# Neighborhood attention plus gated linear attention mixer, followed by mixture of experts

A Trainium2 kernel in raw Bass, and a series of changes to it. Each change is traced through the code, then its result is given.

The kernel projects 512 normalised tokens in 25 matmul units, which rotate over PSUM banks and are counted by unit_done and unit_evicted. Gated linear attention runs over chunks of 64 tokens, while neighborhood attention runs over 16 units (4 head pairs by 4 column blocks) that pass through four probs buffers, each unit being scored, exponentiated, scaled, transposed and multiplied by na_v. The slots of na_v hold value tokens by features: act writes the even slots from PSUM, and dve fills the odd slots from halves of their even neighbours in v_between. The output projection, a router and 32 experts fed from a ring of weight buffers follow. Each engine has its own instruction stream, and explicit semaphores such as p_scaled, pT_done and v_vec order one engine against another.

## The inputs

The reference program's inputs, by name, type and shape:

~~~text
x: float32 [1, 512, 1024]
norm_mix_g: float32 [1, 1024]
w_in: float32 [1, 1024, 3104]
w_g2_f: float32 [1, 16, 256]
b_g_f: float32 [1, 256]
w_g2_b: float32 [1, 16, 256]
b_g_b: float32 [1, 256]
gla_norm_g: float32 [1, 128]
rpb: float32 [1, 8, 15, 31]
w_out: float32 [1, 1024, 1024]
norm_ffn_g: float32 [1, 1024]
w_grp: float32 [1, 1024, 4]
b_grp: float32 [1, 4]
w_exp: float32 [1, 1024, 32]
b_exp: float32 [1, 32]
w_gate: float32 [1, 32, 1024, 512]
w_up: float32 [1, 32, 1024, 512]
w_down: float32 [1, 32, 512, 1024]
final_norm_g: float32 [1024]
~~~

## The kernel

This version passes the check below. Parts that the changes do not touch are left out, as marked.

~~~python
from contextlib import ExitStack
import concourse.bass as bass
from concourse import mybir
ALU = mybir.AluOpType
ACT = mybir.ActivationFunctionType
AX = mybir.AxisListType
F32 = mybir.dt.float32
BF16 = mybir.dt.bfloat16
U32 = mybir.dt.uint32
I32 = mybir.dt.int32
P = 128
D = 1024
T = 512
TT = T // P
KC = D // P
GRID_W = 64
ROWS = T // GRID_W
WIN_W = 16
NA_HEADS, NA_DIM = 8, 64
PAIRS = NA_HEADS // 2
BLK_W = P // ROWS
BLOCKS = GRID_W // BLK_W
KEY_W = 2 * BLK_W
NKEY = KEY_W * ROWS
KEY_START = [min(max(b * BLK_W - WIN_W // 2, 0), GRID_W - KEY_W) for b in range(BLOCKS)]
BIAS_VAR = [0, 1, 1, 2]
RPB_H, RPB_W = 2 * ROWS - 1, 2 * WIN_W - 1
RPB_RUN = RPB_W * (ROWS - 1) + KEY_W + WIN_W
RPB_PAD = WIN_W
GLA_HEADS, DK, DV = 4, 64, 128
CHUNK = 64
NCH = T // CHUNK
HP = GLA_HEADS // 2
RANK = 16
GROUPS, PER_GROUP = 4, 8
EXPERTS = GROUPS * PER_GROUP
FF = 512
FC = FF // P
SLOTS = 64
RING = 3
UNITS = 10
SETS = 4
LAST = EXPERTS - 1
PIECES = 4
EPS = 1e-6
NEG = -1e30
LOWEST = -3e38
UNIT_BANKS = 2
GV_UNITS = range(5, 9)
GR_FIRST = range(9, 9 + UNIT_BANKS)
GLA_BANK = [0] * 6 + [2, 3]
POOL_TILES = 2
Y_BANK = [7, 1]
IN_NQ, IN_NK, IN_NV, IN_GQK, IN_GV, IN_GR, IN_LR = 0, 512, 1024, 1536, 2048, 2560, 3072
def unit_bank(n):
    return 2 + n - GV_UNITS[0] if n in GV_UNITS else n % UNIT_BANKS
def ff_chunk(k):
    return slice(256 * (k // 2) + k % 2, 256 * (k // 2) + 256, 2)
def words(kib):
    return int(kib * 256)
def mixer_and_moe(nc, x, rpb, w_in, w_g2, b_g, gla_g, g_mix, w_out, g_ffn, g_ffn_T, w_r, b_r, w_gate, w_up, w_down, g_fin,
                  c_small, c_mask, c_scan, c_tok, out, limit=SLOTS):
    with ExitStack() as ctx:
        arena = ctx.enter_context(nc.sbuf_tensor("arena", [P, words(219)], F32))
        pbank = [ctx.enter_context(nc.psum_tensor(f"bank{i}", [P, 512], F32)) for i in range(8)]
        upper_b = ctx.enter_context(nc.sbuf_tensor("upper_b", [P, P], BF16))
        ones_b = ctx.enter_context(nc.sbuf_tensor("ones_b", [P, P], BF16))
        both_b = ctx.enter_context(nc.sbuf_tensor("both_b", [P, TT, EXPERTS], BF16))
        y_tok = nc.dram_tensor("y_tok", [2 * T * 2, D // 2], F32).ap()
        def sem(name):
            return ctx.enter_context(nc.semaphore(name))
        def at(kib, *shape):
            n = 1
            for s in shape:
                n *= s
            v = arena[:, words(kib):words(kib) + n]
            if len(shape) == 2:
                return v.rearrange("p (a b) -> p a b", b=shape[1])
            if len(shape) == 3:
                return v.rearrange("p (a b c) -> p a b c", b=shape[1], c=shape[2])
            return v
        hT = at(0, KC, T)
        w_buf = [at(16, KC, 512), at(32, KC, 512)]
        bias = at(48, NA_HEADS, 3, NKEY)
        na_v = at(72, 2 * BLOCKS - 1, 512)
        gz = at(78, 4, T)
        r_exp = at(78, TT, 512)
# ... lines 88 to 104 left out
        scan_keep = at(140, T)
        probs = [at(134 + 2 * i, 2, NKEY) for i in range(4)]
        hT2 = [at(136 + 4 * i, KC, P) for i in range(2)]
        rest2 = [at(128 + 4 * i, KC, P) for i in range(2)]
# ... lines 109 to 122 left out
        st = at(195, 16, P)
        mask = at(203, 3, NKEY)
        w_lr = at(206, KC, 2 * RANK)
        gfb = at(128, D)
# ... lines 127 to 129 left out
        def take(n):
            v = small[:, pos[0]:pos[0] + n]
            pos[0] += n
            return v
# ... lines 134 to 139 left out
        oss, oroot, orstd = (take(16).rearrange("p (t h) -> p t h", t=TT) for _ in range(3))
        nmax, psum_, rsum = (take(32).rearrange("p (u h) -> p u h", h=2) for _ in range(3))
        ssq2, root2, rstd2 = take(TT), take(TT), take(TT)
        ssq3, root3, rstd3 = take(TT), take(TT), take(TT)
# ... lines 144 to 148 left out
        def rtake(*shape):
            n = 1
            for s in shape:
                n *= s
            v = rt[:, rpos[0]:rpos[0] + n]
            rpos[0] += n
            assert rpos[0] <= 768
            if len(shape) == 2:
                v = v.rearrange("p (a b) -> p a b", b=shape[1])
            return v
# ... lines 159 to 175 left out
        def gate_unit(e):
            return at(unit_kib[3 * e % UNITS], KC, FF)
        def up_unit(e):
            return at(unit_kib[(3 * e + 1) % UNITS], KC, FF)
        def wrapped(e):
            return 3 * e % UNITS == UNITS - 1
        def gate_and_up(e, k, cols):
            gate = gate_unit(e)[:, k, cols]
            step = words(unit_kib[(3 * e + 1) % UNITS] - unit_kib[3 * e % UNITS])
            return bass.AP(gate.tensor, gate.offset, [gate.ap[0], [step, 2], gate.ap[-1]])
        def down_unit(e):
            return at(unit_kib[(3 * e + 2) % UNITS], FC, D)
# ... lines 188 to 268 left out
        def x1_by_chunk(t):
            return x1[:, t].rearrange("p (q k) -> p k q", k=KC)
# ... lines 271 to 276 left out
        def _(sp):
# ... lines 278 to 291 left out
            sp.dma_start(scan_keep, c_scan).then_inc(late_in, 16)
            sp.dma_start(gla_gb, gla_g.broadcast_to((P, DV))).then_inc(late_in, 16)
            sp.dma_start(b_r_sb, b_r.broadcast_to((P, GROUPS + EXPERTS))).then_inc(late_in, 16)
            sp.dma_start(tok_c, c_tok).then_inc(late_in, 16)
            for g in range(3, 7):
                sp.wait_ge(unit_done, 1 + 4 * (g - 2))
                sp.dma_start(w_buf[groups[g][1]], win_d[:, :, groups[g][2]:groups[g][2] + 512]).then_inc(win_in[g], 16)
            sp.wait_ge(state_done, NCH - 1)
# ... lines 300 to 306 left out
            def flat(w):
                return w.rearrange("p k f -> p (k f)")
            def load_g(e):
                sp.dma_start(flat(gate_unit(e)), flat(wg_d[e])).then_inc(wg_in[e % SETS], 16)
            def load_u(e):
                sp.dma_start(flat(up_unit(e)), flat(wu_d[e])).then_inc(wu_in[e % SETS], 16)
            def load_d(e):
                sp.dma_start(down_unit(e).rearrange("p (h c) d -> p h (c d)", h=2), wd_d[e]).then_inc(wd_in[e % SETS], 16)
            sp.wait_ge(unit_done, 25)
            load_g(0)
            load_u(0)
# ... lines 318 to 351 left out
            sp.wait_ge(d_done, EXPERTS - 2)
            sp.dma_start(gfb, g_fin.broadcast_to((P, D))).then_inc(gf_in, 16)
            for k in range(2):
                for s in range(RING):
# ... lines 356 to 378 left out
        def _(pe):
            pe.wait_ge(small_in, 16)
            for t in range(TT):
                pe.wait_ge(xs_done, t + 1)
                for k in range(KC):
                    m = pe.transpose(pbank[k][:, t * P:(t + 1) * P], xs[:, t, k * P:(k + 1) * P], ident)
                    if t == TT - 1:
                        m.then_inc(xT_done, 1)
            count = [0]
            def unit(lhs, rhs):
                n = count[0]
                if n in GV_UNITS:
                    pe.wait_ge(z_done, n - GV_UNITS[0] + 1)
                elif n in GR_FIRST:
                    pe.wait_ge(unit_evicted, n - len(GV_UNITS) - UNIT_BANKS + 1)
                elif n >= UNIT_BANKS:
                    pe.wait_ge(unit_evicted, n - UNIT_BANKS + 1)
                for k in range(KC):
                    m = pe.matmul(pbank[unit_bank(n)][:], lhs(k), rhs(k), start=(k == 0), stop=(k == KC - 1))
                m.then_inc(unit_done, 1)
                count[0] += 1
            def weights_stationary(g, m):
                w = w_buf[groups[g][1]]
                unit(lambda k: w[:, k, m * P:(m + 1) * P], lambda k: hT[:, k])
            def tokens_stationary(g, t):
                w = w_buf[groups[g][1]]
                unit(lambda k: hT[:, k, t * P:(t + 1) * P], lambda k: w[:, k])
            def columns_stationary(g, b):
                w = w_buf[groups[g][1]]
                unit(lambda k: hT_cols[:, k, b * P:(b + 1) * P], lambda k: w[:, k])
            pe.wait_ge(win_in[0], 16)
            for k in range(KC):
                j = 32 * (k % 4)
                pe.wait_ge(hT_act if k % 2 else hT_vec, k // 2 + 1)
                m = pe.matmul(pbank[0][j:j + 32], w_lr[:, k], hT[:, k], start=(k < 4), stop=(k >= 4))
            m.then_inc(unit_done, 1)
            count[0] += 1
            pe.wait_ge(win_in[1], 16)
            weights_stationary(1, 0)
            pe.wait_ge(unit_evicted, 1)
            pe.wait_ge(consts_in, 48)
            for m in range(4):
                pe.matmul(pbank[2 + m][:], gE[:, 0, m * P:(m + 1) * P], lr,
                          start=True, stop=True).then_inc(gates_done, 1)
            for m in range(1, 4):
                weights_stationary(1, m)
            for g in (2, 3):
                pe.wait_ge(win_in[g], 16)
                for t in range(TT):
                    tokens_stationary(g, t)
            pe.wait_ge(k_dec_done, 1)
            for m in range(4):
                if m >= 2:
                    pe.wait_ge(k_rows_done, m - 1)
                for t in range(TT):
                    mm = pe.transpose(pbank[6 + m % 2][:, t * P:(t + 1) * P], k_dec[:, m, t * P:(t + 1) * P], ident)
                mm.then_inc(kT_done, 1)
            pe.wait_ge(q_rel_done, 1)
            pe.wait_ge(k_rel_done, 1)
            def scores(d):
                for j in range(NCH // 2):
                    for hp in range(HP):
                        for n in (2 * j, 2 * j + 1):
                            for par in range(2):
                                rows = slice(64 * par, 64 * par + 64)
                                c = (hp * (NCH // 2) + j) * CHUNK
                                mm = pe.matmul(pbank[2 + 2 * d + par][64 * (n % 2):64 * (n % 2) + 64, c:c + CHUNK],
                                               k_rel[rows, 2 * d + hp, n * CHUNK:(n + 1) * CHUNK],
                                               q_rel[rows, 2 * d + hp, n * CHUNK:(n + 1) * CHUNK], start=True, stop=True)
                mm.then_inc(scores_done, 1)
# ... lines 449 to 451 left out
            for s2 in range(4):
                weights_stationary(4, s2)
                if s2 == 0:
                    pe.wait_ge(k_rows_done, 4)
# ... lines 456 to 472 left out
            for m in range(4):
                weights_stationary(5, m)
            pe.wait_ge(st_done, 4)
            pe.wait_ge(state_used, 28)
            pe.wait_ge(q_exp_done, 1)
            def o_bank(t, par):
                return pbank[2 + 2 * par + t // 2]
            def o_cols(t, hp):
                return slice((t % 2) * 256 + hp * DV, (t % 2) * 256 + (hp + 1) * DV)
            for tp in range(TT // 2):
                for t in (2 * tp, 2 * tp + 1):
                    for hp in range(HP):
                        for par in range(2):
                            h = 2 * hp + par
                            pe.matmul(o_bank(t, par)[:, o_cols(t, hp)], st[:, par * 8 + hp * 4 + t], gv[:, t, h * DV:(h + 1) * DV],
                                      start=(t == 2 * tp and hp == 0), stop=False)
                for t in (2 * tp, 2 * tp + 1):
                    for hp in range(HP):
                        for d in range(2):
                            for c in range(2):
                                n = 2 * t + c
                                if n == (0 if d == 0 else NCH - 1):
                                    continue
                                last = t == 2 * tp + 1 and hp == HP - 1 and (d == 1 or n == NCH - 1)
                                for par in range(2):
                                    rows = slice(64 * par, 64 * par + 64)
                                    mm = pe.matmul(o_bank(t, par)[64 * c:64 * c + 64, o_cols(t, hp)],
                                                   q_exp[rows, 2 * d + hp, n * CHUNK:(n + 1) * CHUNK],
                                                   s_prev[rows, 2 * d + hp, n], start=False, stop=last)
                mm.then_inc(o_done, 2)
            NU = PAIRS * BLOCKS
            def na_scores(i):
                pair, b = divmod(i, BLOCKS)
                if i >= 2:
                    pe.wait_ge(s_added, 2 * (i - 1))
                for par in range(2):
                    rows = slice(64 * par, 64 * par + 64)
                    k0 = KEY_START[b] * ROWS
                    mm = pe.matmul(pbank[2 + 2 * (i % 2) + par][:, 0:NKEY], na_q[rows, pair, b * P:(b + 1) * P],
                                   na_k[rows, pair, k0:k0 + NKEY], start=True, stop=True)
                mm.then_inc(s_done, 1)
            pe.wait_ge(win_in[6], 16)
            pe.wait_ge(cols_done, KC)
            for b in range(2):
                columns_stationary(6, b)
            pe.wait_ge(y_done, 16)
            pe.wait_ge(unit_evicted, 21)
            na_scores(0)
            na_scores(1)
            for h in range(GLA_HEADS):
                if h >= 2:
                    pe.wait_ge(yg_evicted, h - 1)
                for t in range(TT):
                    mm = pe.transpose(pbank[6 + h % 2][:, t * P:(t + 1) * P], o_rows[:, t, h * DV:(h + 1) * DV], ident)
                mm.then_inc(yg_done, 1)
            for b in range(2, 4):
                columns_stationary(6, b)
            na_scores(2)
            na_scores(3)
            pe.wait_ge(unit_evicted, 25)
            pe.wait_ge(yg_evicted, GLA_HEADS)
            def gla_share(n):
                j, part = divmod(n, 2)
                if n == 0:
                    pe.wait_ge(wog_in, 32)
                if part == 0:
                    if GLA_BANK[j]:
                        pe.wait_ge(s_added, 2 * (NU - 1))
                    elif j >= 1:
                        pe.wait_ge(og_added, j)
                t, half = divmod(j, 2)
                for k in (2 * part, 2 * part + 1):
                    mm = pe.matmul(pbank[GLA_BANK[j]][:], yT[:, KC // 2 + k, t * P:(t + 1) * P],
                                   w_og[part][:, k % 2, half * 512:(half + 1) * 512], start=(k == 0), stop=(k == KC // 2 - 1))
                if part == 1:
                    mm.then_inc(og_done, 1)
            for i in range(2, NU + 4):
                if 4 <= i < NU:
                    na_scores(i)
                if 4 <= i < NU + 2:
                    gla_share(i - 4)
                if 0 <= i - 2 < NU:
                    u = i - 2
                    pe.wait_ge(p_scaled, u + 1)
                    if u >= 1:
                        pe.wait_ge(pT_evicted, u)
                    for par in range(2):
                        for c in range(2):
                            a = 2 * par + c
                            mm = pe.transpose(pbank[6][:, a * P:(a + 1) * P],
                                              probs[u % 4][:, par, c * P:(c + 1) * P], ident)
                    mm.then_inc(pT_done, 1)
                if 0 <= i - 3 < NU:
                    u = i - 3
                    pair, b = divmod(u, BLOCKS)
                    pe.wait_ge(pT_evicted, u + 1)
                    if u in (1, 2):
                        pe.wait_ge(v_vec, 2 * u + 2)
                    if b == 0 and pair >= 2:
                        pe.wait_ge(yn_evicted, pair - 1)
                    v0 = KEY_START[b] * ROWS // 64
                    for c in range(2):
                        for par in range(2):
                            h = 2 * pair + par
                            mm = pe.matmul(pbank[Y_BANK[pair % 2]][64 * par:64 * par + 64, b * P:(b + 1) * P],
                                           na_v[:, v0 + 2 * c, h * NA_DIM:(h + 1) * NA_DIM], probsT[u % 2][:, 2 * par + c],
                                           start=(c == 0), stop=(c == 1))
                    mm.then_inc(pv_done, 1)
                if i >= NU + 2:
                    gla_share(i - 4)
            def out_proj(t, half):
                if t >= 2:
                    pe.wait_ge(x1_done, 2 * (t - 2) + half + 1)
                for k in range(KC // 2):
                    mm = pe.matmul(pbank[2 * (t % 2) + half][:], yT[:, k, t * P:(t + 1) * P],
                                   w_on[:, k, half * 512:(half + 1) * 512], start=(k == 0), stop=(k == KC // 2 - 1))
                mm.then_inc(wo_done, 1)
            def x1_T(t):
                pe.wait_ge(x1_done, 2 * (t + 1))
                if t >= 1:
                    pe.wait_ge(h2T_act, t)
                    pe.wait_ge(h2T_vec, t)
                for k in range(KC):
                    mm = pe.transpose(pbank[4 + k // 4][:, (k % 4) * P:(k % 4 + 1) * P], x1[:, t, k * P:(k + 1) * P], ident)
                mm.then_inc(h2T_done, 1)
            def router(t):
                pe.wait_ge(h2T_act, t + 1)
                pe.wait_ge(h2T_vec, t + 1)
                if t >= 2:
                    pe.wait_ge(lg_evicted, t - 1)
                for k in range(KC):
                    mm = pe.matmul(pbank[6 + t % 2][:, 0:GROUPS + EXPERTS], hT2[t % 2][:, k], wr_sb[:, k],
                                   start=(k == 0), stop=(k == KC - 1))
                mm.then_inc(lg_done, 1)
# ... lines 607 to 609 left out
            def keep_clock(n):
                for _ in range(n):
                    pe.matmul(pbank[1][:, 0:P], ident, ident, start=True, stop=True)
# ... lines 613 to 639 left out
            def pick_rows(e, t0, t1):
                if t0 == 0:
                    pe.wait_ge(picked, e + 1)
                for t in range(t0, t1):
                    for k in range(KC):
                        for i in range(3):
                            mm = pe.matmul(pbank[3][:, k * SLOTS:(k + 1) * SLOTS], h2_part[t][i][:, k], pick[e % RING][:, t],
                                           start=(t == 0 and k == 0 and i == 0), stop=(t == TT - 1 and k == KC - 1 and i == 2))
                if t1 == TT:
                    mm.then_inc(xt_done, 1)
            def gate_up(e):
# ... lines 651 to 654 left out
                for k in range(KC):
                    if e == LAST and k % (KC // PIECES) == 0:
                        pe.wait_ge(last_gu_in[k // (KC // PIECES)], 32)
                    for half in range(2):
# ... lines 659 to 662 left out
                        else:
                            pe.matmul(both[:, 0], xT[:, k], gate_unit(e)[:, k, cols], start=(k == 0), stop=False)
                            mm = pe.matmul(both[:, 1], xT[:, k], up_unit(e)[:, k, cols], start=False, stop=(k == KC - 1))
                    if e == 0 and k == KC // 2 - 1:
                        mm.then_inc(gu_half_done, 1)
                mm.then_inc(gu_done, 1)
            def hidden_T(e):
                pe.wait_ge(hid_done, e + 1)
                pe.nop(nofuse=True)
                for cc in range(2):
                    mm = pe.transpose(pbank[4][:, cc * P:(cc + 1) * P], hid[e % RING][:, cc:256:2], ident)
                mm.then_inc(ht_done, 1)
# ... lines 675 to 686 left out
            def destinations():
                pe.wait_ge(rows_split, 1)
                for k in range(2):
                    for t in range(TT):
                        for half in range(2):
                            mm = pe.matmul(pbank[7][64 * half:64 * half + 64, 0:2 * EXPERTS], by_slot[k][:, t],
                                           by_expert[k][:, t].rearrange("p a e -> p (a e)"),
                                           start=(k == 0 and t == 0), stop=(k == 1 and t == TT - 1))
                mm.then_inc(rows_summed, 1)
# ... lines 696 to 745 left out
        def _(act):
            def scaled_copy(dst, src, scale):
                return nc.scalar.activation(dst, src, ACT.Identity, scale=scale)
# ... lines 749 to 757 left out
            def gla_q_evict(n, m):
                act.wait_ge(unit_done, n + 1)
                dst = gq[:, m] if m < HP else gk[:, m - HP]
                scaled_copy(dst, pbank[n % 2][:], DK ** -0.5 if m < HP else 1.0).then_inc(unit_evicted, 1)
            def gv_evict(n, t):
                act.wait_ge(unit_done, n + 1)
                nc.scalar.copy(gv[:, t], pbank[unit_bank(n)][:]).then_inc(unit_evicted, 1)
            act.wait_ge(sumsq_done, TT)
            act.wait_ge(unit_done, 1)
            nc.scalar.copy(lr, pbank[0][:]).then_inc(unit_evicted, 1)
            gla_q_evict(1, 0)
            for m in range(4):
# ... lines 770 to 795 left out
            for t in range(TT):
                act.wait_ge(unit_done, 10 + t)
                nc.scalar.copy(rg[:, t], pbank[(9 + t) % 2][:])
                nc.scalar.activation(r_exp[:, t], pbank[(9 + t) % 2][:], ACT.Exp, scale=-1.0).then_inc(unit_evicted, 1)
            act.wait_ge(dec_done, 2)
            act.wait_ge(e4_done, 1)
# ... lines 802 to 811 left out
            for m in range(4):
                act.wait_ge(unit_done, 14 + m)
                nc.scalar.activation(na_q[:, m].rearrange("p (w r) -> p w r", r=ROWS),
                                     pbank[(13 + m) % 2][:].rearrange("p (r w) -> p w r", w=GRID_W),
                                     ACT.Identity, scale=NA_DIM ** -0.5).then_inc(unit_evicted, 1)
            act.wait_ge(k_dec_done, 1)
            for m in range(4):
                act.wait_ge(unit_done, 18 + m)
                nc.scalar.copy(na_k[:, m].rearrange("p (w r) -> p w r", r=ROWS),
                               pbank[(17 + m) % 2][:].rearrange("p (r w) -> p w r", w=GRID_W)).then_inc(unit_evicted, 1)
            def o_slice(t, h):
                hp, par = divmod(h, 2)
                c0 = (t % 2) * 256 + hp * DV
                return pbank[2 + 2 * par + t // 2][:, c0:c0 + DV]
# ... lines 826 to 832 left out
            def v_evict(b):
                act.wait_ge(unit_done, 22 + b)
                nc.scalar.copy(na_v[:, 2 * b], pbank[(21 + b) % 2][:]).then_inc(unit_evicted, 1)
            def na_exp(i):
                act.wait_ge(nmax_done, i + 1)
                for par in range(2):
                    nc.scalar.activation(probs[i % 4][:, par], probs[i % 4][:, par], ACT.Exp, bias=nmax[:, i, par:par + 1],
                                         accum_out=psum_[:, i, par:par + 1]).then_inc(exp_done, 1)
            act.wait_ge(rg_done, TT)
            v_evict(0)
# ... lines 843 to 850 left out
            NU = PAIRS * BLOCKS
# ... lines 852 to 865 left out
            def square(t):
                act.wait_ge(x1_done, 2 * (t + 1))
                nc.scalar.activation(junk2[t], x1[:, t], ACT.Square, accum_out=ssq2[:, t:t + 1]).then_inc(sumsq_done, 1)
            def square_root(t):
                act.wait_ge(ms_done, TT + t + 1)
                nc.scalar.activation(root2[:, t:t + 1], ssq2[:, t:t + 1], ACT.Sqrt).then_inc(root_done, 1)
            def x1_T_evict(t):
                act.wait_ge(h2T_done, t + 1)
                if t >= 2:
                    act.wait_ge(lg_done, t - 1)
                nc.scalar.copy(hT2[t % 2][:, 0:4].rearrange("p a b -> p (a b)"), pbank[4][:]).then_inc(h2T_act, 1)
            def hi(t, ks):
                act.wait_ge(sumsq_done, TT + t + 1)
                act.wait_ge(rstd_done, TT + t + 1)
                nc.scalar.activation(h2_part[t][0][:, ks], x1_by_chunk(t)[:, ks], ACT.Identity,
                                     scale=rstd2[:, t:t + 1]).then_inc(hi_done, 1)
            def mid(t, ks, rests):
                act.wait_ge(rest_done, rests)
                nc.scalar.copy(h2_part[t][1][:, ks], rest2[t % 2][:, ks]).then_inc(mid_done, 1)
# ... lines 885 to 910 left out
            def silu(e):
                act.wait_ge(gu_done, e + 1)
                nc.scalar.activation(hid[e % RING], pbank[e % RING][:, 0:256], ACT.Silu).then_inc(sil_done, 1)
            def hidden_T_evict(e):
                act.wait_ge(ht_done, e + 1)
                nc.scalar.copy(hidT.rearrange("p c h t -> p (c h t)"), pbank[4][:, 0:256]).then_inc(ht_evicted, 1)
# ... lines 917 to 945 left out
        def _(dve):
            def tt(out_, a, b, op):
                return nc.vector.tensor_tensor(out_, a, b, op)
            for t in range(TT):
                dve.wait_ge(sumsq_done, t + 1)
                nc.vector.tensor_scalar(ssq[:, t:t + 1], ssq[:, t:t + 1], 1.0 / D, EPS, ALU.mult, ALU.add).then_inc(ms_done, 1)
                dve.wait_ge(root_done, t + 1)
                nc.vector.reciprocal(rstd[:, t:t + 1], root[:, t:t + 1]).then_inc(rstd_done, 1)
                dve.wait_ge(rstd_done, t + 1)
                nc.vector.tensor_scalar(xs[:, t], x1[:, t], rstd[:, t:t + 1], None, ALU.mult).then_inc(xs_done, 1)
# ... lines 956 to 971 left out
            def spread(v, d, i):
                return v[:, d * half:(d + 1) * half, i:i + 1].broadcast_to((P, half, CHUNK))
            for d in range(2):
                ref = CHUNK // 2 - 1 if d == 0 else CHUNK // 2
                tt(gd_n[:, d * half:(d + 1) * half], gb_n[:, d * half:(d + 1) * half], spread(gb_n, d, ref),
                   ALU.subtract).then_inc(d1_done, 1)
            def per_dir(v):
                return v.rearrange("p (d m) t -> p d (m t)", d=2)
            def same_dirs(v):
                return v.rearrange("p m t -> p (m t)").unsqueeze(1).broadcast_to((P, 2, HP * T))
            dve.wait_ge(e12_done, 1)
            dve.wait_ge(unit_evicted, 3)
            dve.wait_ge(xT_done, KC)
            tt(per_dir(q_rel), per_dir(gE), same_dirs(gq), ALU.mult).then_inc(q_rel_done, 1)
# ... lines 986 to 991 left out
            for t in range(TT):
                dve.wait_ge(unit_evicted, 10 + t)
                nc.vector.tensor_scalar(r_exp[:, t], r_exp[:, t], 1.0, None, ALU.add).then_inc(r_step, 1)
                dve.wait_ge(r_step, 3 * t + 1)
                nc.vector.reciprocal(r_exp[:, t], r_exp[:, t]).then_inc(r_step, 1)
                dve.wait_ge(r_step, 3 * t + 2)
                tt(rg[:, t], rg[:, t], r_exp[:, t], ALU.mult).then_inc(r_step, 1)
                dve.wait_ge(r_step, 3 * t + 3)
                gain = gla_gb.unsqueeze(1).broadcast_to((P, GLA_HEADS, DV))
                rv = rg[:, t].rearrange("p (h v) -> p h v", v=DV)
                tt(rv, rv, gain, ALU.mult).then_inc(rg_done, 1)
            dve.wait_ge(sb_copied, 4)
            for par in range(2):
                for c in range(2):
                    cm = causal[64 * c:64 * c + 64].bitcast(U32).unsqueeze(1).broadcast_to((64, 8, CHUNK))
                    nc.vector.copy_predicated(st[64 * c:64 * c + 64, par * 8:par * 8 + 8, 64 * c:64 * c + 64], cm,
                                              pbank[2 + par][64 * c:64 * c + 64, :].rearrange("p (a i) -> p a i", i=CHUNK)
                                              ).then_inc(st_done, 1)
            dve.wait_ge(rg_done, TT)
            for s in range(NCH - 1):
                dve.wait_ge(state_done, min(s // 2 * 2 + 2, NCH - 1))
                if s:
                    dve.wait_ge(state_used, 4 * s)
                for d in range(2):
                    n, nxt = (s, s + 1) if d == 0 else (NCH - 1 - s, NCH - 2 - s)
                    for hp in range(HP):
                        m = 2 * d + hp
                        new = pbank[6 + n % 2][:, d * 256 + hp * DV:d * 256 + (hp + 1) * DV]
                        if s == 0:
                            nc.vector.tensor_copy(s_prev[:, m, nxt], new).then_inc(state_used, 1)
                        else:
                            nc.vector.scalar_tensor_tensor(s_prev[:, m, nxt], s_prev[:, m, n], dec[:, m, n:n + 1], new,
                                                           ALU.mult, ALU.add).then_inc(state_used, 1)
            dve.wait_ge(oss_done, 16)
            nc.vector.tensor_scalar(oss, oss, 1.0 / DV, EPS, ALU.mult, ALU.add).then_inc(oms_done, 1)
            dve.wait_ge(oroot_done, 1)
            nc.vector.reciprocal(orstd, oroot).then_inc(orstd_done, 1)
            dve.wait_ge(orstd_done, 1)
            for t in range(TT):
                for h in range(GLA_HEADS):
                    hp, par = divmod(h, 2)
                    c0 = (t % 2) * 256 + hp * DV
                    nc.vector.scalar_tensor_tensor(o_rows[:, t, h * DV:(h + 1) * DV],
                                                   pbank[2 + 2 * par + t // 2][:, c0:c0 + DV], orstd[:, t, h:h + 1],
                                                   rg[:, t, h * DV:(h + 1) * DV], ALU.mult, ALU.mult).then_inc(y_done, 1)
            def v_between(b):
                dve.wait_ge(unit_evicted, 22 + b)
                if b > 0:
                    nc.vector.tensor_copy(na_v[64:128, 2 * b - 1], na_v[0:64, 2 * b]).then_inc(v_vec, 1)
                if b < BLOCKS - 1:
                    nc.vector.tensor_copy(na_v[0:64, 2 * b + 1], na_v[64:128, 2 * b]).then_inc(v_vec, 1)
            v_between(0)
            v_between(1)
            NU = PAIRS * BLOCKS
            nc.vector.tensor_copy(upper_b[:], upper).then_inc(router_ready, 1)
            nc.vector.memset(ones_b[:], 1.0).then_inc(router_ready, 1)
            dve.wait_ge(g2_in, 48)
            tt(wr_sb, wr_sb, gffn.unsqueeze(2).broadcast_to((P, KC, GROUPS + EXPERTS)), ALU.mult).then_inc(router_ready, 1)
            dve.wait_ge(bias_done, 3 * NA_HEADS)
            def scale_probs(u):
                dve.wait_ge(exp_done, 2 * u + 2)
                nc.vector.reciprocal(rsum[:, u], psum_[:, u]).then_inc(rsum_done, 1)
                dve.wait_ge(rsum_done, u + 1)
                tt(probs[u % 4], probs[u % 4], rsum[:, u].unsqueeze(2).broadcast_to((P, 2, NKEY)), ALU.mult).then_inc(p_scaled, 1)
            for i in range(NU + 5):
                if i == 2:
                    scale_probs(1)
                    v_between(2)
                if i == 3:
                    v_between(3)
                if i % 2 == 0 and i >= 6:
                    j = i // 2 - 3
                    dve.wait_ge(og_done, j + 1)
                    xv = x1[:, j // 2, (j % 2) * 512:(j % 2 + 1) * 512]
                    tt(xv, xv, pbank[GLA_BANK[j]][:], ALU.add).then_inc(og_added, 1)
                if i < NU:
                    pair, b = divmod(i, BLOCKS)
                    dve.wait_ge(s_done, i + 1)
                    if i >= 4:
                        dve.wait_ge(pT_done, i - 3)
                    for par in range(2):
                        tt(probs[i % 4][:, par], pbank[2 + 2 * (i % 2) + par][:, 0:NKEY], bias[:, 2 * pair + par, BIAS_VAR[b]],
                           ALU.add).then_inc(s_added, 1)
                    dve.wait_ge(s_added, 2 * (i + 1))
                    nc.vector.tensor_reduce(nmax[:, i], probs[i % 4], AX.X, ALU.max, negate=True).then_inc(nmax_done, 1)
                if 1 <= i <= NU and i != 2:
                    scale_probs(i - 1)
            n_step = [0]
            def then(ins):
                n_step[0] += 1
                ins.then_inc(route_step, 1)
                dve.wait_ge(route_step, n_step[0])
            def route(t0, t1):
                dve.wait_ge(lg_done, t1)
                n = t1 - t0
                ts = slice(t0, t1)
                for t in range(t0, t1):
                    lp = pbank[6 + t % 2][:, 0:GROUPS + EXPERTS]
                    nc.vector.scalar_tensor_tensor(lg[:, t, 0:GROUPS], lp[:, 0:GROUPS], rstd2[:, t:t + 1],
                                                   b_r_sb[:, 0:GROUPS], ALU.mult, ALU.add)
                    nc.vector.scalar_tensor_tensor(lg[:, t, 8:], lp[:, GROUPS:], rstd2[:, t:t + 1],
                                                   b_r_sb[:, GROUPS:], ALU.mult, ALU.add).then_inc(lg_evicted, 1)
                dve.wait_ge(lg_evicted, t1)
                for t in range(t0, t1):
                    m = nc.vector.max(gtop[:, t], lg[:, t, 0:8])
                then(m)
                for t in range(t0, t1):
                    m = nc.vector.max_index(itop8[:, t], gtop[:, t], lg[:, t, 0:8])
                then(m)
                then(nc.vector.tensor_copy(gidx[:, ts], itop8[:, ts, 0:1]))
                then(tt(ghot[:, ts], iota[:, 0:GROUPS].unsqueeze(1).broadcast_to((P, n, GROUPS)),
                        gidx[:, ts].broadcast_to((P, n, GROUPS)), ALU.is_equal))
                for t in range(t0, t1):
                    m = tt(prod[:, t].rearrange("p (g e) -> p g e", g=GROUPS), lg[:, t, 8:].rearrange("p (g e) -> p g e", g=GROUPS),
                           ghot[:, t].unsqueeze(2).broadcast_to((P, GROUPS, PER_GROUP)), ALU.mult)
                then(m)
                for t in range(t0, t1):
# ... lines 1109 to 1116 left out
                then(nc.vector.tensor_copy(eid[:, ts], eidx[:, ts, 0:2]))
                then(nc.vector.scalar_tensor_tensor(eid[:, ts], gidx[:, ts].broadcast_to((P, n, 2)), float(PER_GROUP),
                                                    eid[:, ts], ALU.mult, ALU.add))
                for k in range(2):
                    m = tt(hot[k][:, ts], iota[:, 0:EXPERTS].unsqueeze(1).broadcast_to((P, n, EXPERTS)),
                           eid[:, ts, k:k + 1].broadcast_to((P, n, EXPERTS)), ALU.is_equal)
                then(m)
                tt(both_b[:, ts], hot[0][:, ts], hot[1][:, ts], ALU.add).then_inc(both_done, n)
            nc.vector.memset(lg[:, :, GROUPS:8], LOWEST)
            dve.wait_ge(og_added, 2 * TT)
            def residual(t):
                for half in range(2):
                    dve.wait_ge(wo_done, 2 * t + half + 1)
                    xv = x1[:, t, half * 512:(half + 1) * 512]
                    tt(xv, xv, pbank[2 * (t % 2) + half][:], ALU.add).then_inc(x1_done, 1)
            def norm2(t):
                dve.wait_ge(sumsq_done, TT + t + 1)
                nc.vector.tensor_scalar(ssq2[:, t:t + 1], ssq2[:, t:t + 1], 1.0 / D, EPS, ALU.mult, ALU.add).then_inc(ms_done, 1)
                dve.wait_ge(root_done, TT + t + 1)
                nc.vector.reciprocal(rstd2[:, t:t + 1], root2[:, t:t + 1]).then_inc(rstd_done, 1)
            def x1_T_evict(t):
                dve.wait_ge(h2T_done, t + 1)
                if t >= 2:
                    dve.wait_ge(lg_done, t - 1)
                nc.vector.tensor_copy(hT2[t % 2][:, 4:8].rearrange("p a b -> p (a b)"), pbank[5][:]).then_inc(h2T_vec, 1)
            def rest(t, ks, his):
                dve.wait_ge(rstd_done, TT + t + 1)
                dve.wait_ge(hi_done, his)
                if t >= 2:
                    dve.wait_ge(parts_done, t - 1)
                nc.vector.scalar_tensor_tensor(rest2[t % 2][:, ks], x1_by_chunk(t)[:, ks], rstd2[:, t:t + 1],
                                               h2_part[t][0][:, ks], ALU.mult, ALU.subtract).then_inc(rest_done, 1)
# ... lines 1149 to 1171 left out
            def pick_slots(e):
                nc.vector.tensor_tensor(pick[e % RING], iota.unsqueeze(1).broadcast_to((P, TT, SLOTS)),
                                        code[:, :, e:e + 1].broadcast_to((P, TT, SLOTS)), ALU.is_equal).then_inc(picked, 1)
            def slots_and_weights():
                nc.vector.tensor_reduce(most, pbank[6][:, TT * EXPERTS:(TT + 1) * EXPERTS], AX.X, ALU.max).then_inc(most_done, 1)
                tt(gexp, lg[:, :, 0:GROUPS], gtop[:, :, 0:1].broadcast_to((P, TT, GROUPS)), ALU.subtract).then_inc(cdiff_done, 1)
                tt(ediff, etop[:, :, 1:2], etop[:, :, 0:1], ALU.subtract).then_inc(cdiff_done, 1)
                for k in range(2):
                    then(tt(prod, hot[k], cum, ALU.mult))
                    then(nc.vector.tensor_reduce(rank[:, :, k:k + 1], prod, AX.X, ALU.add))
                for k in range(2):
                    tt(by_slot[k], iota.unsqueeze(1).broadcast_to((P, TT, SLOTS)),
                       rank[:, :, k:k + 1].broadcast_to((P, TT, SLOTS)), ALU.is_equal)
                    nc.vector.tensor_scalar(by_expert[k][:, :, 1], hot[k], row_odd, None, ALU.mult)
# ... lines 1186 to 1203 left out
            def rows_T_evict(e):
                dve.wait_ge(xt_done, e + 1)
                tt(xT, pbank[3][:].rearrange("p (k t) -> p k t", k=KC), gffn_pk.unsqueeze(2).broadcast_to((P, KC, SLOTS)),
                   ALU.mult).then_inc(xt_evicted, 1)
            def hidden(e):
                dve.wait_ge(sil_done, e + 1)
                tt(hid[e % RING], pbank[e % RING][:, 256:512], hid[e % RING], ALU.mult).then_inc(hid_done, 1)
            def y_evict(e):
                dve.wait_ge(d_done, e + 1)
                if e >= RING:
                    dve.wait_ge(y_stored[e % RING], 16 * (e // RING))
                nc.vector.tensor_copy(y_sb[e % RING], pbank[5 + e % RING][:]).then_inc(y_evicted, 1)
# ... lines 1216 to 1219 left out
            def join_destinations():
                dve.wait_ge(rows_summed, 1)
                nc.vector.scalar_tensor_tensor(tab_f, pbank[7][:, 0:EXPERTS], 256.0, half_col.broadcast_to((P, EXPERTS)),
                                               ALU.mult, ALU.add).then_inc(rows_joined, 1)
                dve.wait_ge(rows_joined, 1)
                tt(tab_f, tab_f, pbank[7][:, EXPERTS:2 * EXPERTS], ALU.add).then_inc(rows_joined, 1)
                dve.wait_ge(rows_joined, 2)
                nc.vector.tensor_copy(tab_u, tab_f).then_inc(dest_done, 1)
# ... lines 1228 to 1236 left out
            def final_norm(t):
                dve.wait_ge(sumsq_done, 2 * TT + t + 1)
                nc.vector.tensor_scalar(ssq3[:, t:t + 1], ssq3[:, t:t + 1], 1.0 / D, EPS, ALU.mult, ALU.add).then_inc(ms_done, 1)
                dve.wait_ge(root_done, 2 * TT + t + 1)
                nc.vector.reciprocal(rstd3[:, t:t + 1], root3[:, t:t + 1]).then_inc(rstd_done, 1)
                dve.wait_ge(rstd_done, 2 * TT + t + 1)
                if t >= POOL_TILES:
                    nc.vector.scalar_tensor_tensor(res[:, t], x2[:, t], rstd3[:, t:t + 1], gfb, ALU.mult,
                                                   ALU.mult).then_inc(res_done, 1)
# ... lines 1246 to 1290 left out
        def _(pool):
# ... lines 1292 to 1300 left out
            pool.wait_ge(e12_done, 2)
            pool.wait_ge(unit_evicted, 5)
            def per_dir(v):
                return v.rearrange("p (d m) t -> p d (m t)", d=2)
# ... lines 1305 to 1356 left out
def kernel(**inputs):
# ... lines 1358 to 1366 left out
    ins = {
# ... lines 1368 to 1370 left out
        "w_g2": np.tile(w_g2, (4, 1)),
# ... lines 1372 to 1384 left out
    for name, v in ins.items():
        v = np.ascontiguousarray(v)
        arrays["in_" + name] = v
        args.append(nc.dram_tensor("in_" + name, v.shape, mybir.dt.from_np(v.dtype), kind="ExternalInput").ap())
    args.append(nc.dram_tensor("out0", (1, T, D), F32, kind="ExternalOutput").ap())
# ... lines 1390 to 1392 left out
~~~

## The check

Each version is built for the chip and then run in the instruction-level simulator with its race detector on. The run must end, and the outputs must be finite and agree with the reference within bounds. A version can fail by a data race (a PSUM bank conflict among them), a semaphore race, a deadlock, NaN or inf, wrong values, a read of memory that it has not written, or a refusal by the build. The simulator fills memory that was never written with NaN and refuses most reads of bytes that still belong to an earlier tile.

## Change 1, to the kernel above

~~~diff
--- before.py
+++ after.py
@@ -48,6 +48,7 @@
 UNIT_BANKS = 2
 GV_UNITS = range(5, 9)
 GR_FIRST = range(9, 9 + UNIT_BANKS)
+V_BANKS = [6, 7, 0, 1]
 GLA_BANK = [0] * 6 + [2, 3]
 POOL_TILES = 2
 Y_BANK = [7, 1]
@@ -566,8 +567,8 @@
                     u = i - 3
                     pair, b = divmod(u, BLOCKS)
                     pe.wait_ge(pT_evicted, u + 1)
-                    if u in (1, 2):
-                        pe.wait_ge(v_vec, 2 * u + 2)
+                    if u == 0:
+                        pe.wait_ge(v_vec, 2 * BLOCKS - 2)
                     if b == 0 and pair >= 2:
                         pe.wait_ge(yn_evicted, pair - 1)
                     v0 = KEY_START[b] * ROWS // 64
@@ -1048,16 +1049,9 @@
             dve.wait_ge(g2_in, 48)
             tt(wr_sb, wr_sb, gffn.unsqueeze(2).broadcast_to((P, KC, GROUPS + EXPERTS)), ALU.mult).then_inc(router_ready, 1)
             dve.wait_ge(bias_done, 3 * NA_HEADS)
-            def scale_probs(u):
-                dve.wait_ge(exp_done, 2 * u + 2)
-                nc.vector.reciprocal(rsum[:, u], psum_[:, u]).then_inc(rsum_done, 1)
-                dve.wait_ge(rsum_done, u + 1)
-                tt(probs[u % 4], probs[u % 4], rsum[:, u].unsqueeze(2).broadcast_to((P, 2, NKEY)), ALU.mult).then_inc(p_scaled, 1)
             for i in range(NU + 5):
                 if i == 2:
-                    scale_probs(1)
                     v_between(2)
-                if i == 3:
                     v_between(3)
                 if i % 2 == 0 and i >= 6:
                     j = i // 2 - 3
@@ -1074,8 +1068,12 @@
                            ALU.add).then_inc(s_added, 1)
                     dve.wait_ge(s_added, 2 * (i + 1))
                     nc.vector.tensor_reduce(nmax[:, i], probs[i % 4], AX.X, ALU.max, negate=True).then_inc(nmax_done, 1)
-                if 1 <= i <= NU and i != 2:
-                    scale_probs(i - 1)
+                if 1 <= i <= NU:
+                    dve.wait_ge(exp_done, 2 * i)
+                    nc.vector.reciprocal(rsum[:, i - 1], psum_[:, i - 1]).then_inc(rsum_done, 1)
+                    dve.wait_ge(rsum_done, i)
+                    tt(probs[(i - 1) % 4], probs[(i - 1) % 4], rsum[:, i - 1].unsqueeze(2).broadcast_to((P, 2, NKEY)),
+                       ALU.mult).then_inc(p_scaled, 1)
             n_step = [0]
             def then(ins):
                 n_step[0] += 1
~~~

The change runs v_between(2) and v_between(3) together at dve's i == 2, scales probs in plain order after each step's nmax, replaces pe's two v_vec waits with one for all six copies at u == 0, and adds V_BANKS. Two things are to be checked: whether dve can reach all six v_vec increments without needing pe past that wait, and whether probs[i % 4] is reused only after its transposes.

`v_between` makes one, two, two and one increments for b = 0 to 3, six in all, and `2 * BLOCKS - 2` is 6. The last two calls wait for `unit_evicted` 24 and 25, which follow units 23 and 24. pe issues those units before its loop, and its own `pe.wait_ge(unit_evicted, 25)` also stands before the loop. Steps 0 and 1 of dve need s_done 1 and 2, from `na_scores(0)` and `na_scores(1)`, and exp_done 2, which nmax_done 1 releases. pe meets the new wait in its step i == 3, so nothing that dve needs for the sixth copy lies behind it.

Step i of dve writes `probs[i % 4]`, last used by unit i - 4. For i >= 4 the add follows `dve.wait_ge(pT_done, i - 3)`, a count reached by the transposes of unit i - 4. The scaling in step i touches `probs[(i - 1) % 4]`, a different buffer, after `dve.wait_ge(exp_done, 2 * i)`. Unit 1 is now scaled at the end of step 2, whose scores come from `na_scores(2)`, also issued before pe's loop. Each buffer takes a new unit's scores only after the old unit's transposes.

Verdict: it passes the check.

Result: the version passed the check.

## Change 2, on top of change 1

~~~diff
--- before.py
+++ after.py
@@ -48,7 +48,6 @@
 UNIT_BANKS = 2
 GV_UNITS = range(5, 9)
 GR_FIRST = range(9, 9 + UNIT_BANKS)
-V_BANKS = [6, 7, 0, 1]
 GLA_BANK = [0] * 6 + [2, 3]
 POOL_TILES = 2
 Y_BANK = [7, 1]
@@ -567,8 +566,6 @@
                     u = i - 3
                     pair, b = divmod(u, BLOCKS)
                     pe.wait_ge(pT_evicted, u + 1)
-                    if u == 0:
-                        pe.wait_ge(v_vec, 2 * BLOCKS - 2)
                     if b == 0 and pair >= 2:
                         pe.wait_ge(yn_evicted, pair - 1)
                     v0 = KEY_START[b] * ROWS // 64
~~~

The change deletes the unused V_BANKS and pe's only wait on v_vec, the one before the first product of na_v with probsT. Two things are to be checked: whether p_scaled and pT_evicted order every v_between copy before the matmul that reads its slot of na_v, and whether the product at u == 0 reads only slots of na_v that unit_evicted already covers.

In dve's step i == 2 the order is `v_between(2)`, `v_between(3)`, the two adds, the reduce, the reciprocal, and the multiply that brings p_scaled to 2. `v_between(0)` and `v_between(1)` come before the loop. The Trainium skill's PSUM page says that VectorE's queue is strict FIFO and that an update attached to an engine instruction fires on its completion. p_scaled 2 therefore stands behind all six copies.

pe's step i == 3 first handles u = 1 of the transposes, with `pe.wait_ge(p_scaled, u + 1)`, a wait for 2. Only after that, in the same step, comes the product for u == 0. Every product follows that wait on pe's queue, and `pe.wait_ge(pT_evicted, u + 1)` adds the readiness of probsT.

For u == 0, `KEY_START[0]` is 0, so v0 is 0 and the slots read are 0 and 2. They are written by `v_evict(0)` and `v_evict(1)`, increments 22 and 23 of unit_evicted, and pe has passed `pe.wait_ge(unit_evicted, 25)`. The odd slots 1, 3 and 5 are first read at u = 1 and u = 2, behind the same p_scaled wait.

Verdict: it passes the check.

Result: the version passed the check.

## Change 3, on top of change 2

~~~diff
--- before.py
+++ after.py
@@ -405,6 +405,8 @@
                 unit(lambda k: hT[:, k, t * P:(t + 1) * P], lambda k: w[:, k])
             def columns_stationary(g, b):
                 w = w_buf[groups[g][1]]
+                if b >= UNIT_BANKS:
+                    pe.wait_ge(v_vec, 2 * (b - UNIT_BANKS) + 1)
                 unit(lambda k: hT_cols[:, k, b * P:(b + 1) * P], lambda k: w[:, k])
             pe.wait_ge(win_in[0], 16)
             for k in range(KC):
@@ -535,6 +537,7 @@
                 j, part = divmod(n, 2)
                 if n == 0:
                     pe.wait_ge(wog_in, 32)
+                    pe.wait_ge(v_vec, 2 * BLOCKS - 2)
                 if part == 0:
                     if GLA_BANK[j]:
                         pe.wait_ge(s_added, 2 * (NU - 1))
~~~

The change makes pe wait on v_vec before the last two columns_stationary units and, for all six copies, before the first gla_share. Two things are to be checked: whether the counts awaited in columns_stationary are reached by v_between(0) and v_between(1) alone, and whether dve reaches the sixth v_vec increment without needing anything pe issues after the wait in gla_share.

`columns_stationary(6, 2)` waits for v_vec 1 and `columns_stationary(6, 3)` for v_vec 3. `v_between(0)` makes one copy and `v_between(1)` two, so the counts 1 and 3 are reached by those calls alone. dve waits for unit_evicted 22 and 23 in them, the evictions of units 21 and 22, which pe issued in `for b in range(2):`. Units 23 and 24 already demand unit_evicted 22 and 23 in `unit`, so the new waits add only dve's copies, and those stand ahead of dve's loop. The o_rows work before them rests on matmuls issued earlier, and pe has passed `pe.wait_ge(y_done, 16)`.

The sixth increment belongs to `v_between(3)` at the top of dve's step 2. It needs unit_evicted 25, for which pe waits before its loop. Steps 0 and 1 need s_done 1 and 2, from `na_scores(0)` and `na_scores(1)`, and exp_done 2, which follows nmax_done 1. The first `gla_share` is in pe's step i == 4, behind `pe.wait_ge(p_scaled, u + 1)` for 2, and dve makes that increment at the end of step 2, after the copies. The circle never closes.

Verdict: it passes the check.

Result: the version passed the check.

## Change 4, on top of change 2

~~~diff
--- before.py
+++ after.py
@@ -405,6 +405,8 @@
                 unit(lambda k: hT[:, k, t * P:(t + 1) * P], lambda k: w[:, k])
             def columns_stationary(g, b):
                 w = w_buf[groups[g][1]]
+                if b >= UNIT_BANKS:
+                    pe.wait_ge(v_vec, 2 * (b - UNIT_BANKS) + 1)
                 unit(lambda k: hT_cols[:, k, b * P:(b + 1) * P], lambda k: w[:, k])
             pe.wait_ge(win_in[0], 16)
             for k in range(KC):
@@ -535,6 +537,7 @@
                 j, part = divmod(n, 2)
                 if n == 0:
                     pe.wait_ge(wog_in, 32)
+                    pe.wait_ge(v_vec, 2 * BLOCKS - 2)
                 if part == 0:
                     if GLA_BANK[j]:
                         pe.wait_ge(s_added, 2 * (NU - 1))
@@ -1033,11 +1036,12 @@
                                                    pbank[2 + 2 * par + t // 2][:, c0:c0 + DV], orstd[:, t, h:h + 1],
                                                    rg[:, t, h * DV:(h + 1) * DV], ALU.mult, ALU.mult).then_inc(y_done, 1)
             def v_between(b):
-                dve.wait_ge(unit_evicted, 22 + b)
+                dve.wait_ge(unit_done, 22 + b)
+                v = pbank[(21 + b) % 2]
                 if b > 0:
-                    nc.vector.tensor_copy(na_v[64:128, 2 * b - 1], na_v[0:64, 2 * b]).then_inc(v_vec, 1)
+                    nc.vector.tensor_copy(na_v[64:128, 2 * b - 1], v[0:64, :]).then_inc(v_vec, 1)
                 if b < BLOCKS - 1:
-                    nc.vector.tensor_copy(na_v[0:64, 2 * b + 1], na_v[64:128, 2 * b]).then_inc(v_vec, 1)
+                    nc.vector.tensor_copy(na_v[0:64, 2 * b + 1], v[64:128, :]).then_inc(v_vec, 1)
             v_between(0)
             v_between(1)
             NU = PAIRS * BLOCKS
~~~

The change makes v_between copy from the PSUM bank once unit_done is reached, instead of from na_v after unit_evicted, and adds v_vec waits on pe in columns_stationary and gla_share. Two things are to be checked: whether those waits keep pe from overwriting pbank[0] or pbank[1] before v_between has read it, and whether v_between and v_evict may read one bank with no order between them.

Unit 23 writes bank 1 after v_vec 1, reached when `v_between(0)` has read that bank. Unit 24 writes bank 0 after v_vec 3, reached when `v_between(1)` has read it. The first `gla_share` overwrites `pbank[0]` after v_vec 6, and `Y_BANK` first selects bank 1 at u = 4, in pe's step 7, later still. pe is held off both banks until dve has read them.

For b = 0, dve's `nc.vector.tensor_copy(na_v[0:64, 2 * b + 1], v[64:128, :])` reads bank 1, partitions 64 to 127, after `unit_done` 22. `v_evict(0)` on act reads `pbank[(21 + b) % 2][:]`, the same bank over all 128 partitions, after the same `unit_done` 22. One matmul releases both. dve no longer waits for unit_evicted 22 here, and `act.wait_ge(rg_done, TT)` covers only dve work from before the o_rows products.

The two reads can therefore overlap in quadrants 64-95 and 96-127. The Trainium skill's PSUM page says that two engines on one bank and quadrant collide, reads against reads included, and that the readers mostly get wrong data.

Verdict: it fails with a data race.

Result: the version failed with a data race.

~~~text
PsumBankConflict: PSUM bank conflict (core 0): Activation READ(bank1) and the earlier DVE READ(bank1) both use PSUM bank 1, partitions 64-95, and nothing orders them: the earlier instruction is DVE instruction #94 and engine Activation is only synchronized with DVE instructions through #76. Two engines may not access one 2048-byte PSUM bank within the same 32-partition quadrant at the same time, reads included and whether or not their bytes overlap (here partitions 64-127 on DVE and 0-127 on Activation): the bank is one single-ported RAM per partition and the hardware does not arbitrate. On trn2 the NEFF runs to completion and NRT reports TRAINIUM_NC_ERROR_TYPE_PSUM_COLLISION (NRT_EXEC_COMPLETED_WITH_ERR, code 1004), a colliding read can return corrupted data and a colliding Activation or DVE write is mostly dropped; measured for every pairing of a PE write, an Activation read or write and a DVE read or write in one block, clean across quadrants and across banks. Order the two with a semaphore wait, or put them on different banks. (neuron-cc's scheduler fences such pairs, in a pass concourse does not run; Tile serializes the accesses to each PSUM bank.)
[cut]
~~~

## Change 5, on top of change 1

~~~diff
--- before.py
+++ after.py
@@ -48,7 +48,6 @@
 UNIT_BANKS = 2
 GV_UNITS = range(5, 9)
 GR_FIRST = range(9, 9 + UNIT_BANKS)
-V_BANKS = [6, 7, 0, 1]
 GLA_BANK = [0] * 6 + [2, 3]
 POOL_TILES = 2
 Y_BANK = [7, 1]
@@ -526,8 +525,8 @@
                 for t in range(TT):
                     mm = pe.transpose(pbank[6 + h % 2][:, t * P:(t + 1) * P], o_rows[:, t, h * DV:(h + 1) * DV], ident)
                 mm.then_inc(yg_done, 1)
-            for b in range(2, 4):
-                columns_stationary(6, b)
+            for m in range(2, 4):
+                weights_stationary(6, m)
             na_scores(2)
             na_scores(3)
             pe.wait_ge(unit_evicted, 25)
~~~

The change computes the last two units of group 6 with weights_stationary in place of columns_stationary and deletes the unused V_BANKS. Two things are to be checked: whether those units leave in their banks the token-by-feature layout, in column order, that v_evict copies into na_v, and whether hT still holds the activations those units need when pe reads it.

`columns_stationary` passes a slice of `hT_cols` as the stationary operand and `w[:, k]` as the moving one. The Trainium skill's TensorE page gives a matmul as `lhsT.T @ rhs`, so that unit leaves 128 tokens of block b on the partitions and 512 features along the columns. `weights_stationary(6, m)` swaps the roles: `w[:, k, m * P:(m + 1) * P]` is stationary and `hT[:, k]` moves. Its bank holds 128 features on the partitions and 512 tokens along the columns, also 128 by 512, so every shape still fits.

`v_evict(2)` and `v_evict(3)` copy those banks unchanged into `na_v[:, 4]` and `na_v[:, 6]`. Element [p, c] of slot 4 is feature 256 + p of token c, where the products expect a token on p and a feature on c. `v_between` carries this into the upper half of slot 3 and into both halves of slot 5.

As for `hT`, intact contents would not help: the na_q eviction shows its columns in "(r w)" order, while the copies into na_v reorder nothing. Blocks b = 1, 2 and 3 each read at least one of slots 3 to 6, so wrong values enter the neighborhood attention of those three blocks.

Verdict: it gives wrong values.

Result: the version gave wrong values.

~~~text
output 0 (1, 512, 1024): relative error 3.240e-01 (under 2e-2 is asked for); farthest at (0, 495, 822): -10.975096702575684 for 13.469724655151367
~~~
